# A change to a kernel

A Trainium2 kernel in Tile. Each change is traced through the code before it is run; then its result is given, and at the end why.

## The inputs

From the reference program:

~~~python
D_MODEL = 1024
BATCH = 1
SEQ = 256
DEPTH = 1
N_HEADS = 8
HEAD_DIM = 64
ATTN_WIDTH = N_HEADS * HEAD_DIM
MOBA_BLOCK = 256
MOBA_TOPK = 3
Q_CHUNK = 64
ROPE_THETA = 500000.0
ROT_DIM = HEAD_DIM // 4
CONV_GROUPS = 8
CONV_WIDTH = 512
CONV_K = 3
D_FF = 2816
FFN_CONV_K = 3
GATE_WIDTH = 2 * D_MODEL
IN_WIDTH = 3 * ATTN_WIDTH + 3 * CONV_WIDTH + GATE_WIDTH
DEEPNORM_ALPHA = (2.0 * DEPTH) ** 0.25
DEEPNORM_BETA = (8.0 * DEPTH) ** -0.25
LN_EPS = 1e-5
kernel_name = "hybrid_moba_shortconv_convffn_deepnorm"
_drawn_inputs = setup_inputs
def setup_inputs(seed: int = 0) -> dict:
    key = jax.random.key(seed)
    ks = jax.random.split(key, 16)
    f32 = jnp.float32
    nrm = lambda k, shape, s: jax.random.normal(k, shape, f32) * s
    return {
        "x": jax.random.normal(ks[0], (BATCH, SEQ, D_MODEL), f32),
        "positions": jnp.broadcast_to(jnp.arange(SEQ, dtype=jnp.int32), (BATCH, SEQ)),
        "w_in": nrm(ks[1], (DEPTH, D_MODEL, IN_WIDTH), D_MODEL ** -0.5),
        "b_gate": nrm(ks[2], (DEPTH, GATE_WIDTH), 0.1),
        "w_attn_out": nrm(ks[3], (DEPTH, ATTN_WIDTH, D_MODEL), ATTN_WIDTH ** -0.5),
        "conv_w_mix": nrm(ks[4], (DEPTH, CONV_K, CONV_WIDTH), CONV_K ** -0.5),
        "w_conv_out": nrm(ks[5], (DEPTH, CONV_WIDTH, D_MODEL), CONV_WIDTH ** -0.5),
        "w_o": nrm(ks[6], (DEPTH, D_MODEL, D_MODEL), DEEPNORM_BETA * D_MODEL ** -0.5),
        "ln1_g": 1.0 + nrm(ks[7], (DEPTH, D_MODEL), 0.02),
        "ln1_b": nrm(ks[8], (DEPTH, D_MODEL), 0.02),
        "w_up": nrm(ks[9], (DEPTH, D_MODEL, 2 * D_FF), D_MODEL ** -0.5),
        "conv_w_ffn": nrm(ks[10], (DEPTH, FFN_CONV_K, 2 * D_FF), FFN_CONV_K ** -0.5),
        "w_down": nrm(ks[11], (DEPTH, D_FF, D_MODEL), DEEPNORM_BETA * D_FF ** -0.5),
        "ln2_g": 1.0 + nrm(ks[12], (DEPTH, D_MODEL), 0.02),
        "ln2_b": nrm(ks[13], (DEPTH, D_MODEL), 0.02),
    }
def setup_inputs(seed=0):
    import zlib
    import numpy as np
    out = dict(_drawn_inputs(seed))
    spreads = {}
    factors = {'b_gate': 5.188, 'ln1_g': 2.749, 'ln1_b': 2.867, 'ln2_g': 2.891, 'ln2_b': 2.747}
    for name, (base, spread) in spreads.items():
        noise = np.random.default_rng([zlib.crc32(name.encode()), seed]).standard_normal(out[name].shape)
        drawn = base * np.exp(spread * noise) if base else spread * noise
        out[name] = __import__('jax').numpy.asarray(drawn.astype(out[name].dtype))
    for name, factor in factors.items():
        out[name] = (out[name] * factor).astype(out[name].dtype)
    return out
~~~

## The kernel

This version passes the check below. Parts that the changes do not touch are left out, as marked.

~~~python
import math
from contextlib import ExitStack
import concourse.bass as bass
import concourse.tile as tile
from concourse import mybir
from concourse._compat import with_exitstack
F32 = mybir.dt.float32
F32R = mybir.dt.float32r
BF16 = mybir.dt.bfloat16
I32 = mybir.dt.int32
AF = mybir.ActivationFunctionType
ALU = mybir.AluOpType
P = 128
S = 256
D = 1024
KT = D // P
H = 8
HD = 64
AW = 512
CW = 512
DFF = 2816
NP = DFF // P
ALPHA = 2.0 ** 0.25
EPS = 1e-5
SCALE = 1.0 / math.sqrt(HD)
NEG = -1e30
INV_FREQ = [1.0, 0.1939227432012558, 0.03760603070259094, 0.007292664609849453,
            0.0014142135623842478, 0.00027424818836152554, 5.318295734468848e-05,
            1.0313385246263351e-05]
TWO_PI = 6.283185307179586
PI_LO = 3.1415925
MAGIC = 12582912.0
def two_pi_parts(n, bits):
    parts, rest = [], TWO_PI
    for _ in range(n):
        e = math.floor(math.log2(rest))
        q = 2.0 ** (e - bits + 1)
        c = math.floor(rest / q) * q
        parts.append(c)
        rest -= c
    parts.append(rest)
    return parts
CHUNK = 1024
PIECES = {c: (0, 512, 1024) for c in (1, 3, 5)}
OFF_V, OFF_B, OFF_C, OFF_H, OFF_G = 2 * AW, 3 * AW, 3 * AW + CW, 3 * AW + 2 * CW, 3 * AW + 3 * CW
TAIL = 8
GATES = ((0, 0), (1, 0), (0, 1), (1, 1))
GROUPS = NP // 2
def ffn_order():
    order = []
    for c in range(1, GROUPS):
        order.append(("u", c))
        if c in DOWN_AFTER:
            order.append(("d", DOWN_AFTER.index(c)))
    done = sum(kind == "d" for kind, _ in order)
    return order + [("d", d) for d in range(done, GROUPS)]
DOWN_AFTER = (3, 5, 7, 9)
FFN_ORDER = ffn_order()
def plan():
    chunks, units, first = [], [], {}
    def chunk(*us):
        for k, n, blocks in us:
            assert k * n in (S, CHUNK)
            chunks.append([len(units)])
            units.append((len(units), 0, k, n, blocks))
    def mark(name):
        first[name] = len(units)
    def cols(w, c0):
        chunk(*[(8, P, [(w, 0, 8, c0 + u * P, c0 + (u + 1) * P)]) for u in range(2)])
    def rows(w, k):
        chunk(*[(1, D, [(w, k + u, k + u + 1, 0, D)]) for u in range(2)])
    mark("qk")
    for k in range(KT):
        chunk((1, S, [("xT", k, k + 1, 0, S)]), (2, 512, [("w_in", k, k + 1, 0, 1024)]))
    def wide(w, c0):
        for half in range(2):
            chunk(*[(2, 512, [(w, k, k + 2, c0, c0 + 512)]) for k in (4 * half, 4 * half + 2)])
# ... lines 78 to 90 left out
    for kind, c in [("u", 0)] + FFN_ORDER:
# ... lines 92 to 95 left out
        for half in range(2):
            chunk(*[(2, 512, [("w_up", k, k + 1, c0, c0 + 256)
                              for k in (4 * half + 2 * u, 4 * half + 2 * u + 1)
                              for c0 in (256 * c, DFF + 256 * c)]) for u in range(2)])
    return chunks, units, first
def transfers(chunks, units):
    out, at = [], 0
    for c, us in enumerate(chunks):
        end = units[us[-1]][1] + units[us[-1]][2] * units[us[-1]][3]
        cuts = PIECES.get(c, (0, end))
        assert cuts[-1] == end
        out.append([])
        for a, b in zip(cuts, cuts[1:]):
            out[c].append((a, b, at))
            at += P * (b - a)
    return out
@with_exitstack
def layer_kernel(ctx: ExitStack, tc: tile.TileContext, x, wpack, cpack, b_gate, ln1_g, ln1_b, ln2_g, ln2_b, out):
    nc = tc.nc
    cst = ctx.enter_context(tc.tile_pool(name="cst", bufs=1))
    big = ctx.enter_context(tc.tile_pool(name="big", bufs=1))
    wp = ctx.enter_context(tc.tile_pool(name="wp", bufs=1))
    tmp = ctx.enter_context(tc.tile_pool(name="tmp", bufs=1))
    psum = ctx.enter_context(tc.tile_pool(name="psum", bufs=4, space=bass.MemoryType.PSUM))
    single = ExitStack()
    ps_pool = single.enter_context(tc.tile_pool(name="ps", bufs=4, space=bass.MemoryType.PSUM))
    ctx.enter_context(tc.manual_schedule())
    def acc_bank(name):
        return psum.tile([P, 512], F32, tag="acc", name=name)
    def ps_bank(name):
        return ps_pool.tile([P, 512], F32, tag="ps", name=name)
    def scratch(shape, name, bufs=None, tag="scr"):
        return tmp.tile(shape, F32, tag=tag, name=name, bufs=bufs or 5)
    RAW_BUFS, HL_BUFS, PR_BUFS = 6, 9, 4
    TURN = nc.sync
    chunks, plan_units, U = plan()
    blocks = transfers(chunks, plan_units)
    units = [dict(chunk=c, off=off, shape=(k, n), h=None, l=None) for c, off, k, n, _ in plan_units]
    raws = []
    TN = {}
    HOMES = {U["wo"]: ("xT", 0, 2), U["wo"] + 1: ("xT", 1, 2), U["u", 0] + 3: ("e8", 0, 1)}
    def issue_dma(c):
        while len(raws) <= c and len(raws) < len(chunks):
            i = len(raws)
            if i < U[OFF_B] and i % 2 == 0:
                t = scratch([P, S], f"x{i // 2}")
            else:
                t = wp.tile([P, CHUNK], F32, tag="raw", name=f"raw{i}", bufs=RAW_BUFS)
            raws.append(t)
            for a, b, off in blocks[i]:
                nc.sync.dma_start(t[:, a:b], wpack[off:off + P * (b - a)].rearrange("(p n) -> p n", p=P))
    def order_for(u):
        c = u + RAW_BUFS - 1
        issue_dma(max(c, min(2 * c - u, U[OFF_B] - 1)) if u < U[OFF_B] else c)
    def alloc(u, part, tag):
        k, n = units[u]["shape"]
        home = HOMES.get(u)
        if home:
            tag, i, count = home
            if (tag, "w") not in TN:
                TN[tag, "w"] = big.tile([P, 2 * count, CHUNK], F32R, tag=tag, name=f"w_{tag}")
            units[u][part] = TN[tag, "w"][:, 2 * i + (part == "l")].rearrange("p (k n) -> p k n", k=k)
            return
        t = wp.tile([P, CHUNK + 2], F32R, tag=tag, name=f"{tag}{u}", bufs=HL_BUFS)
        units[u][part] = t[:, 0:k * n].rearrange("p (k n) -> p k n", k=k)
        units[u]["+" + part] = t
    def split_start(u):
        order_for(u)
        alloc(u, "h", "wh")
        alloc(u, "l", "wl")
    SUMS = {u: (e + 2 * (d - GROUPS)) % TAIL for d in range(GROUPS - TAIL // 2, GROUPS) for e in range(2) for u in [U["d", d] + e]}
    def split_h(u):
        order_for(u)
        alloc(u, "h", "wh")
        nc.scalar.activation(units[u]["h"], raw_of(u), AF.Copy)
        if u in SUMS:
            j = SUMS[u]
            nc.scalar.activation(scratch([P, 512], f"sum{j}"), raw_of(u)[:, 0, 512:1024], AF.Copy,
                                 accum_out=rowsum[:, j:j + 1])
    def split_l(u):
        alloc(u, "l", "wl")
        nc.vector.tensor_tensor(units[u]["l"], raw_of(u), units[u]["h"].bitcast(F32), op=ALU.subtract)
        if u in SUMS:
            j = SUMS[u]
            h, l = (units[u]["+" + part][:, CHUNK:CHUNK + 2] for part in "hl")
            both = rowsum[:, j:j + 1].to_broadcast([P, 2])
            nc.gpsimd.tensor_copy(h, both)
            nc.gpsimd.tensor_tensor(l, both, h.bitcast(F32), op=ALU.subtract)
    def raw_of(u):
        un = units[u]
        k, n = un["shape"]
        return raws[un["chunk"]][:, un["off"]:un["off"] + k * n].rearrange("p (k n) -> p k n", k=k)
    def split_part(u, k0, k1, eng=None):
        un = units[u]
        hl_split(un["h"][:, k0:k1], un["l"][:, k0:k1], raw_of(u)[:, k0:k1], eng)
    def split(u, eng=None):
        if u < len(units) and units[u]["h"] is None:
            split_start(u)
            split_part(u, 0, units[u]["shape"][0], eng)
    def hl_split(h, l, src, eng=None):
        nc.scalar.activation(h, src, AF.Copy)
        (eng or nc.vector).tensor_tensor(l, src, h.bitcast(F32), op=ALU.subtract)
    ones = nc.const_aps.tensor(1.0, [P, P], BF16)
    ident = cst.tile([P, P], F32, name="ident")
    nc.gpsimd.memset(ident, 0.0)
    nc.gpsimd.affine_select(out=ident, in_=ident, compare_op=ALU.not_equal, fill=1.0, base=0,
                            pattern=[[-1, P]], channel_multiplier=1)
    issue_dma(3)
    warm = ps_bank("warm")
    def warm_up(n):
        for i in range(n):
            nc.tensor.matmul(warm[:, 0:P], ones, ones, start=True, stop=True)
    warm_up(34)
    mask = tmp.tile([P, 512], F32, tag="gb", name="mask", bufs=2)
    nc.gpsimd.memset(mask[:, 0:384], 0.0)
    nc.gpsimd.affine_select(out=mask[:, 256:384], in_=mask[:, 256:384], compare_op=ALU.is_ge, fill=NEG, base=0,
                            pattern=[[-1, P]], channel_multiplier=1)
    nc.gpsimd.affine_select(out=mask[:, 0:128], in_=mask[:, 0:128], compare_op=ALU.is_ge, fill=NEG, base=0,
                            pattern=[[-1, P]], channel_multiplier=1)
    MASK = [mask[:, 0:128], mask[:, 128:384]]
    PCOL = [slice(0, 128), slice(128, 384)]
    neghalf = cst.tile([P, 1], F32, name="neghalf")
    nc.gpsimd.memset(neghalf, -0.5)
    neghalf2 = cst.tile([P, 1], F32, name="neghalf2")
    rowsum = cst.tile([P, TAIL + 2], F32, name="rowsum")
    mean = cst.tile([P, 4], F32, name="mean")
    invf = cst.tile([P, 8], F32, name="invf")
    for i, f in enumerate(INV_FREQ):
        nc.gpsimd.memset(invf[:, i:i + 1], f)
    consts = cst.tile([P, 146], F32, name="consts")
    posi = consts[:, 144:146].bitcast(I32)
    xT = big.tile([P, KT, 2, S], F32R, tag="xT", name="xT")
    xh, xl = xT[:, :, 0], xT[:, :, 1]
    def w_ffn(tap, j):
        return consts[:, tap * 44 + j:tap * 44 + j + 1]
    def w_mix(tap, j):
        return consts[:, 132 + tap * 4 + j:133 + tap * 4 + j]
    cs = cst.tile([P, 2, 2, 8], F32, name="cs")
    RT = {}
    def rope_tables(step):
        if step == 0:
            posf = cst.tile([P, 2], F32, name="posf")
            nc.vector.tensor_copy(posf, posi)
            RT["a"] = taps[0][:, 0, 1:17].rearrange("p (t f) -> p t f", t=2)
            nc.vector.tensor_tensor(RT["a"], posf[:, :, None].to_broadcast([P, 2, 8]),
                                    invf[:, None, :].to_broadcast([P, 2, 8]), op=ALU.mult)
            RT["n"], RT["r"] = (taps[0][:, 0, c:c + 32].rearrange("p (i t f) -> p i t f", i=2, t=2) for c in (17, 49))
        ang, n, r = RT["a"], RT["n"], RT["r"]
        parts = two_pi_parts(6, 4)
        if step == 0:
            for f, ph in ((0, 0.25), (1, 0.0)):
                nc.vector.tensor_scalar(n[:, f], ang, 1.0 / TWO_PI, ph, op0=ALU.mult, op1=ALU.add)
            nc.vector.tensor_scalar(n, n, MAGIC, MAGIC, op0=ALU.add, op1=ALU.subtract)
        elif step == 1:
            for f in range(2):
                nc.vector.scalar_tensor_tensor(r[:, f], n[:, f], -parts[0], ang, op0=ALU.mult, op1=ALU.add)
            for c in parts[1:3]:
                nc.vector.scalar_tensor_tensor(r, n, -c, r, op0=ALU.mult, op1=ALU.add)
        else:
            for c in parts[3:]:
                nc.vector.scalar_tensor_tensor(r, n, -c, r, op0=ALU.mult, op1=ALU.add)
            nc.vector.tensor_scalar(r[:, 0], r[:, 0], math.pi / 2, None, op0=ALU.add)
            nc.vector.tensor_scalar(r, r, PI_LO, -PI_LO, op0=ALU.min, op1=ALU.max)
            nc.scalar.activation(cs, r, AF.Sin)
    def mm3(o, ah, al, bh, bl, start, stop):
        nc.tensor.matmul(o, ah, bh, start=start, stop=False)
        nc.tensor.matmul(o, ah, bl, start=False, stop=False)
        nc.tensor.matmul(o, al, bh, start=False, stop=stop)
    def unit_rows(u, k0, banks, ah, al, first, last, ts=(0, 1)):
        un = units[u]
        nk = un["shape"][0]
        for t in ts:
            for k in range(nk):
                mm3(banks[t], ah[:, k0 + k, t * P:(t + 1) * P], al[:, k0 + k, t * P:(t + 1) * P],
                    un["h"][:, k, :], un["l"][:, k, :], first and k == 0, last and k == nk - 1)
    def unit_cols(u, o, bh, bl, n0=0):
        un = units[u]
        nk = un["shape"][0]
        for k in range(nk):
            wh, wl = un["h"][:, k, n0:n0 + P], un["l"][:, k, n0:n0 + P]
            nc.tensor.matmul(o, wh, bh[:, k, :], start=k == 0, stop=False)
            nc.tensor.matmul(o, wh, bl[:, k, :], start=False, stop=False)
            nc.tensor.matmul(o, wl, bh[:, k, :], start=False, stop=k == nk - 1)
    def unit_cols_wide(u, bank, b):
        un = units[u]
        nk = un["h"].shape[1]
        for k in range(nk):
            nc.tensor.matmul(bank, un["h"][:, k, :], b[:, k].rearrange("p a s -> p (a s)"), start=k == 0, stop=False)
        for k in range(nk):
            nc.tensor.matmul(bank[:, 0:S], un["l"][:, k, :], b[:, k, 0], start=False, stop=k == nk - 1)
    LA = 4
    cur = {"u": 0}
    def ahead(u):
        for v in range(cur["u"], u + LA + 1):
            split(v)
        cur["u"] = max(cur["u"], u + LA + 1)
    QUADS = P // 32
    turned = ctx.enter_context(tc.tile_pool(name="turned", bufs=2, space=bass.MemoryType.DRAM))
    taps = [cst.tile([P, 2, S + 1], F32, name=f"tap{r}") for r in range(2)]
    second = tmp.tile([P, S + 1], F32, tag="z", name="second", bufs=1)
    for tap in taps:
        nc.gpsimd.memset(tap[:, :, 0:1], 0.0)
    nc.gpsimd.memset(second[:, 0:1], 0.0)
    def rows_of(x):
        return x.rearrange("p (b i) -> p b i", i=32)
    def turn512(out, rows):
        nc.vector.transpose(out.rearrange("p q g i -> p g q i"), rows.rearrange("p (g q j) -> p g q j", g=4, j=32))
    qk = big.tile([P, 2, 2, AW], F32, tag="rows", name="qk")
    qks = big.tile([P, 2, QUADS, 2, 4, 32], F32, tag="x", name="qks")
    qkT = big.tile([P, 2, KT, S], F32R, tag="b16", name="qkT")
    vpt = big.tile([P, 3584], F32R, tag="c16", name="vpt")
    vp = vpt[:, 0:2048].rearrange("p (t g e d) -> p t g e d", t=2, g=4, e=4)
    PT = [vpt[:, 2048:3584].rearrange("p (a j n) -> p a j n", a=2, j=2)]
    aT = big.tile([P, 2, 4, S], F32R, tag="d8", name="aT")
    yT = big.tile([P, 2, 4, S], F32R, tag="e8", name="yT")
    def rope(t):
        xv = qk[:, t].rearrange("p a (h d) -> p (a h) d", d=HD)[:, :, 0:16].rearrange("p h (i f) -> p h i f", i=2)
        a = scratch([P, 16, 2, 8], f"ra{t}")
        b = scratch([P, 16, 2, 8], f"rb{t}")
        co = cs[:, 0, t][:, None, None, :].to_broadcast([P, 16, 2, 8])
        si = cs[:, 1, t][:, None, None, :].to_broadcast([P, 16, 2, 8])
        nc.vector.tensor_tensor(a, xv, co, op=ALU.mult)
        nc.vector.tensor_tensor(b, xv, si, op=ALU.mult)
        nc.vector.tensor_tensor(xv[:, :, 0, :], a[:, :, 0, :], b[:, :, 1, :], op=ALU.subtract)
        nc.vector.tensor_tensor(xv[:, :, 1, :], a[:, :, 1, :], b[:, :, 0, :], op=ALU.add)
    def qk_turn(t):
        for a in range(2):
            turn512(qks[:, t, :, a], qk[:, t, a])
    def qk_write(t):
        if t == 0:
            TN["qkd"] = turned.tile([P, 2, QUADS, 256], F32, tag="qk", name="qkd", bufs=1)
        for b in range(QUADS):
            nc.sync.dma_start(TN["qkd"].rearrange("(q j) t b r -> j t b q r", q=QUADS)[:, t, b],
                              qks[32 * b:32 * b + 32, t].rearrange("j q a g i -> j q (a g i)"))
    def qk_read():
        land = TN["qkl"] = big.tile([P, 2, QUADS, KT, 32], F32, tag="rows", name="qkl")
        nc.sync.dma_start(land.rearrange("p t b f i -> p (t b f i)"), TN["qkd"].rearrange("p t b r -> p (t b r)"))
    def qkl(n):
        return TN["qkl"].rearrange("p t b f i -> p f (t b) i")[:, 2 * n:2 * n + 2]
    def qk_part(a, n):
        return qkT[:, a, 2 * n:2 * n + 2, :].rearrange("p f (b i) -> p f b i", i=32)
    def qk_high(n):
        nc.scalar.activation(qk_part(0, n), qkl(n), AF.Copy)
    def qk_low(n):
        nc.vector.tensor_tensor(qk_part(1, n), qkl(n), qk_part(0, n).bitcast(F32), op=ALU.subtract)
    SB, SM, PR = {}, {}, {}
    def scores(ps):
        for p in ps:
            SB[p] = [ps_bank(f"s{p}_{j}") for j in range(2)]
        for p in ps:
            for t in range(2):
                n = (t + 1) * P
                for a, b in ((0, 0), (0, 1), (1, 0)):
                    for j in range(2):
                        hs = slice(j * HD, (j + 1) * HD)
                        nc.tensor.matmul(SB[p][j][:, t * 256:t * 256 + n], qkT[hs, a, p, t * P:(t + 1) * P],
                                         qkT[hs, b, 4 + p, 0:n], start=a + b == 0, stop=a == 1)
    def masked(p, t):
        if t == 0:
            SM[p] = (scratch([P, 2, 384], f"sm{p}", tag="pr", bufs=PR_BUFS),
                     tmp.tile([P, 16], F32, tag="st", name=f"st{p}", bufs=4))
        sm, st = SM[p]
        for j in range(2):
            nc.vector.tensor_tensor_reduce(
                out=sm[:, j, PCOL[t]], in0=SB[p][j][:, t * 256:t * 256 + P * (t + 1)], in1=MASK[t], scale=SCALE,
                scalar=-3.0e38, op0=ALU.add, op1=ALU.max, accum_out=st[:, 2 * t + j:2 * t + j + 1])
        if t == 1:
            nc.vector.tensor_scalar(st[:, 4:8], st[:, 0:4], -1.0, None, op0=ALU.mult)
    def exps(p):
        sm, st = SM[p]
        for t in range(2):
            for j in range(2):
                i = 2 * t + j
                nc.scalar.activation(sm[:, j, PCOL[t]], sm[:, j, PCOL[t]], AF.Exp, bias=st[:, 4 + i:5 + i],
                                     accum_out=st[:, 8 + i:9 + i])
        PR[p] = (sm, st)
    def normalize(p):
        pr, st = PR[p]
        for t in range(2):
            for j in range(2):
                i = 2 * t + j
                nc.scalar.activation(pr[:, j, PCOL[t]], pr[:, j, PCOL[t]], AF.Copy, scale=st[:, 12 + i:13 + i])
    def inverse(p):
        st = PR[p][1]
        nc.vector.reciprocal(st[:, 12:16], st[:, 8:12])
    def probs_turn(p):
        pr = PR[p][0]
        stg = scratch([P, QUADS, 6, 32], f"ps{p}", tag="ps", bufs=2)
        nc.vector.transpose(stg.rearrange("p q m i -> p m q i"),
                            pr.rearrange("p j n -> p (j n)").rearrange("p (m q i) -> p m q i", q=QUADS, i=32))
        TN["ps", p] = stg
    def probs_write(p):
        d = turned.tile([P, QUADS, 192], F32, tag="pt", name=f"pd{p}")
        TN["pd", p] = d
        nc.sync.dma_start(d, TN.pop(("ps", p)).rearrange("p q m i -> p q (m i)"))
    def probs_read(p):
        land = PR.pop(p)[0].rearrange("p j n -> p (j n)").rearrange("p (b m i) -> p b m i", b=QUADS, i=32)
        d = TN.pop(("pd", p))
        for q in range(QUADS):
            nc.sync.dma_start(land[32 * q:32 * q + 32].rearrange("j b m i -> j b (m i)"),
                              d.rearrange("(b j) q r -> j b q r", b=QUADS)[:, :, q])
        TN["pl", p] = land.rearrange("p b m i -> p m b i")
    def probs_part(p, a):
        return PT[p % 3][:, a].rearrange("p j (m b i) -> p (j m) b i", m=3, i=32)
    def probs_high(p):
        if 0 < p < 3:
            PT.append(big.tile([P, 2, 2, 384], F32R, tag=("x", "rows")[p - 1], name=f"PT{p}"))
        nc.scalar.activation(probs_part(p, 0), TN["pl", p], AF.Copy)
    def probs_low(p):
        nc.vector.tensor_tensor(probs_part(p, 1), TN.pop(("pl", p)), probs_part(p, 0).bitcast(F32), op=ALU.subtract)
    def attend(p):
        PR[p, "o"] = [ps_bank(f"av{p}_{j}") for j in range(2)]
        for j in range(2):
            b = PR[p, "o"][j]
            v = [vp[:, t, p, 2 * j:2 * j + 2].rearrange("p e d -> p (e d)") for t in range(2)]
            nc.tensor.matmul(b.rearrange("p (a q) -> p a q", a=2), v[0], PT[p % 3][:, :, j, 0:256], start=True, stop=False)
            nc.tensor.matmul(b.rearrange("p (a q) -> p a q", a=2)[:, :, 128:256], v[1], PT[p % 3][:, :, j, 256:384],
                             start=False, stop=True)
    def attend_act(p):
        PR[p, "c"] = scratch([P, 2, S], f"ac{p}")
        for j in range(2):
            hs, ls = slice(j * HD, (j + 1) * HD), slice((1 - j) * HD, (2 - j) * HD)
            nc.scalar.activation(PR[p, "c"][hs, 0], PR[p, "o"][j][hs, S:2 * S], AF.Copy)
            nc.scalar.activation(PR[p, "c"][hs, 1], PR[p, "o"][j][ls, 0:S], AF.Copy)
    def attend_dve(p):
        c = PR[p, "c"]
        for j in range(2):
            hs = slice(j * HD, (j + 1) * HD)
            nc.vector.tensor_tensor(c[hs, 0], PR[p, "o"][j][hs, 0:S], c[hs, 0], op=ALU.add)
        nc.gpsimd.tensor_tensor(c[:, 0], c[:, 0], c[:, 1], op=ALU.add)
    def attend_high(p):
        nc.scalar.activation(aT[:, 0, p, :], PR[p, "c"][:, 0], AF.Copy)
    def attend_low(p):
        nc.vector.tensor_tensor(aT[:, 1, p, :], PR.pop((p, "c"))[:, 0], aT[:, 0, p, :].bitcast(F32), op=ALU.subtract)
    tasks, ended, pending = [], {}, []
    QK_LATE = 3
    def task(name, needs, act=None, dve=None, cost=0.0, pe=None):
        tasks.append((name, needs, act, dve, cost, pe))
# ... lines 434 to 459 left out
    def evac_rows(i, banks):
        for t in range(2):
            nc.scalar.activation(qk[:, t, i, :], banks[t], AF.Copy)
    def v_high(t):
        nc.scalar.activation(vp[:, t, :, 0:4:3], GB["v"][t].rearrange("p (g e d) -> p g e d", g=4, e=2), AF.Copy)
    def v_low(t):
        nc.vector.tensor_tensor(vp[:, t, :, 1:3], GB["v"][t].rearrange("p (g e d) -> p g e d", g=4, e=2),
                                vp[:, t, :, 0:4:3].bitcast(F32), op=ALU.subtract)
    C0 = U[OFF_B]
    def x_split(k):
        hl_split(xh[:, k, :], xl[:, k, :], raws[2 * k])
    def qk_split(k):
        if k < KT:
            x_split(k)
            u = U["qk"] + 2 * k + 1
            if k < 3:
                split_start(u)
                split_part(u, 0, 1)
                split_part(u, 1, 2)
            split(u)
    banks = [[acc_bank(f"{m}{t}") for t in range(2)] for m in "qk"]
    def qk_passes(k, m, ts, ps):
        un = units[U["qk"] + 2 * k + 1]
        wh, wl = un["h"][:, m, :], un["l"][:, m, :]
        for t in ts:
            for p in ps:
                nc.tensor.matmul(banks[m][t], (xl if p == 2 else xh)[:, k, t * P:(t + 1) * P], wl if p == 1 else wh,
                                 start=k == 0 and p == 0, stop=k == KT - 1 and p == 2)
# ... lines 488 to 511 left out
    CB = {}
    def conv_h_act():
        CB["h"] = [scratch([P, CW], f"ch{t}") for t in range(2)]
        for t in range(2):
            nc.scalar.activation(CB["h"][t], GB["h"][t], AF.Copy)
    def conv_z(t):
        z = CB["h"][t]
        nc.vector.tensor_tensor(z, GB["c"][t], z, op=ALU.mult)
        turn512(CB["s"][:, 0, t], z)
    def conv_b(t):
        if t == 0:
            CB["s"] = big.tile([P, 2, 2, QUADS, 4, 32], F32, tag="x", name="convs")
        turn512(CB["s"][:, 1, t], GB["b"][t])
    def conv_write(n):
        d = turned.tile([2, P, 512], F32, tag="cv", name=f"cvd{n}")
        CB["d", n] = d
        nc.sync.dma_start(d.rearrange("t p n -> p t n"), CB["s"][:, n].rearrange("p t q g i -> p t (q g i)"))
    def conv_read(n):
        if n == 1:
            CB["l"] = big.tile([P, 2, 2 * QUADS, 4, 32], F32, tag="rows", name="convl")
        dv = CB.pop(("d", n)).rearrange("t (b j) (q r) -> j (t b) q r", b=QUADS, q=QUADS)
        for q in range(QUADS):
            nc.sync.dma_start(CB["l"][32 * q:32 * q + 32, n].rearrange("j b g i -> j b (g i)"), dv[:, :, q])
    def mix_act(g):
        nc.scalar.activation(rows_of(taps[g % 2][:, 0, 1:S + 1]), CB["l"][:, 0, :, g], AF.Copy, scale=w_mix(0, g))
    def mix_dve(g):
        z, sec = CB["l"][:, 0, :, g], second
        nc.vector.scalar_tensor_tensor(rows_of(sec[:, 1:S + 1]), z, w_mix(1, g), rows_of(taps[g % 2][:, 0, 0:S]),
                                       op0=ALU.mult, op1=ALU.add)
        nc.vector.scalar_tensor_tensor(z, z, w_mix(2, g), rows_of(sec[:, 0:S]), op0=ALU.mult, op1=ALU.add)
    def mix_pool(g):
        z = CB["l"][:, 0, :, g]
        nc.gpsimd.tensor_tensor(z, z, CB["l"][:, 1, :, g], op=ALU.mult)
    def mix_high(h):
        nc.scalar.activation(yT[:, 0, 2 * h:2 * h + 2].rearrange("p g (b i) -> p g b i", i=32),
                             CB["l"][:, 0].rearrange("p b g i -> p g b i")[:, 2 * h:2 * h + 2], AF.Copy)
    def mix_low(h):
        part = [yT[:, a, 2 * h:2 * h + 2].rearrange("p g (b i) -> p g b i", i=32) for a in range(2)]
        nc.vector.tensor_tensor(part[1], CB["l"][:, 0].rearrange("p b g i -> p g b i")[:, 2 * h:2 * h + 2],
                                part[0].bitcast(F32), op=ALU.subtract)
    GB = {}
    gates = None
    def gate_bias(i):
        branch, half = GATES[i]
        GB["b", i] = tmp.tile([P, 512], F32, tag="gb", name=f"gb{i}", bufs=2)
        nc.sync.dma_start(GB["b", i], bass.AP(tensor=b_gate.tensor, offset=b_gate.offset + branch * D + half * 512,
                                              ap=[[0, P], [1, 512]]))
    def gate_dve(i, t):
        nc.vector.tensor_tensor(gates[:, i, t], GB["g", i][t], GB["b", i], op=ALU.add)
    def gate_act(i, t):
        nc.scalar.activation(gates[:, i, t], gates[:, i, t], AF.Sigmoid)
    def rope_turn(t):
        rope(t)
        qk_turn(t)
        qk_write(t)
    MX = {}
    def mix_conv(t, n):
        g = gates[:, 2 * n + 1, t]
        nc.vector.tensor_tensor(g, g, GB["co", t, n], op=ALU.mult)
    def mix_attn(t, n):
        g, c = gates[:, 2 * n, t], gates[:, 2 * n + 1, t]
        nc.vector.tensor_tensor(g, g, GB["ao", t, n], op=ALU.mult)
    def mix_add(t, n):
        g, c = gates[:, 2 * n, t], gates[:, 2 * n + 1, t]
        (nc.vector if t and n else nc.gpsimd).tensor_tensor(g, g, c, op=ALU.add)
    def mix_turn(t, n):
        g = gates[:, 2 * n, t]
        MX["s", t, n] = scratch([P, QUADS, 4, 32], f"ms{t}{n}")
        turn512(MX["s", t, n], g)
    def mix_write(t, n):
        MX["d", t, n] = turned.tile([P, 512], F32, tag="mx", name=f"md{t}{n}")
        nc.sync.dma_start(MX["d", t, n], MX.pop(("s", t, n)).rearrange("p q g i -> p (q g i)"))
    def mix_read(t, n):
        land = MX["l", t, n] = scratch([P, QUADS, 4, 32], f"ml{t}{n}")
        d = MX.pop(("d", t, n)).rearrange("(b j) (q r) -> j b q r", b=QUADS, q=QUADS)
        for q in range(QUADS):
            nc.sync.dma_start(land[32 * q:32 * q + 32].rearrange("j b g i -> j b (g i)"), d[:, :, q])
    def mT_part(a, t, n):
        return mT[:, a, 4 * n:4 * n + 4, t * P:(t + 1) * P].rearrange("p g (b i) -> p g b i", i=32)
    def mixed(t, n):
        nc.scalar.activation(mT_part(0, t, n), MX["l", t, n].rearrange("p b g i -> p g b i"), AF.Copy)
        nc.vector.tensor_tensor(mT_part(1, t, n), MX.pop(("l", t, n)).rearrange("p b g i -> p g b i"),
                                mT_part(0, t, n).bitcast(F32), op=ALU.subtract)
    def load_ln1(c, i):
        TN["ln1", c, i] = scratch([P, 512], f"ln1{c}{i}", tag="pr", bufs=PR_BUFS)
        g = (ln1_g, ln1_b)[i]
        nc.gpsimd.dma_start(TN["ln1", c, i], bass.AP(tensor=g.tensor, offset=g.offset + 512 * c, ap=[[0, P], [1, 512]]))
    def load_x(t):
        if t == 0:
            TN["x"] = big.tile([P, 2, D], F32, tag="x", name="xr")
        nc.sync.dma_start(TN["x"][:, t], x[0, t * P:(t + 1) * P])
    LATE = dict(cy=((0, 1), (4, 6)), ay=((2, 3), (5, 7)), ma=((2, 3), (5, 7)), mt=((3, 4), (6, 7)), mw=((4, 5), (7, 8)),
                mr=((5, 6), (8, 9)))
    def late_task(name, early, late=None):
        for t in range(2):
            for n in range(2):
                gate = [(("gg", 2 * n + (name == "cy"), t), 0)] if name in ("cy", "ay") else []
                task((name, t, n), [(("late", LATE[name][t][n]), 0)] + gate, early and (lambda t=t, n=n: early(t, n)),
                     late and (lambda t=t, n=n: late(t, n)))
# ... lines 611 to 670 left out
    def mid_ahead(k):
        la = LA + max(0, min(2, (k - 8) // 4))
        while done["h"] < min(k + la + 2, MID):
            split_h(C0 + done["h"])
            done["h"] += 1
        while done["l"] < min(k + la + 1, MID):
            split_l(C0 + done["l"])
            done["l"] += 1
    def mid_slot(k, budget=1.6):
        step(k, budget, mid_ahead)
    ended["start"] = 0
    MID = U["co", 0] + 8 - C0
# ... lines 683 to 690 left out
    gates = big.tile([P, 4, 2, 512], F32, tag="b16", name="gates")
# ... lines 692 to 700 left out
    mT = big.tile([P, 2, KT, S], F32R, tag="c16", name="mT")
    Y0 = U["co", 0] - C0
    SPLITS = {2: (9,), 3: (10,), 4: (11,), 5: (12, 13), 6: (14,), 7: (15,), 8: (16, 17), 9: (18, 19), 10: (20,)}
    def late_ahead(k):
        mid_ahead(k)
        for j in SPLITS.get(k - Y0, ()):
            split_h(U["co", 0] - 1 + j)
        for j in SPLITS.get(k - Y0, ()):
            split_l(U["co", 0] - 1 + j)
    def late_slot(k):
        ended["late", k - Y0] = k
        step(k, 9, late_ahead)
# ... lines 713 to 716 left out
    OUTPUTS = [(nm, 0, n) for nm in ("co", "ao") for n in range(2)] + [(nm, 1, n) for n in range(2) for nm in ("co", "ao")]
    for nm, t, n in OUTPUTS:
        src = yT if nm == "co" else aT
        bank = GB[nm, t, n] = (acc_bank if nm == "co" else ps_bank)(f"{nm}{t}{n}")
        for c in range(2):
            unit_rows(U[nm, n] + c, 2 * c, {t: bank}, src[:, 0], src[:, 1], c == 0, c == 1, ts=(t,))
# ... lines 723 to 725 left out
    def norm_stats(r, stats, pieces):
        mv = tmp.tile([P, 4], F32, tag="mv", name="mv", bufs=4)
        nc.vector.bn_aggr(mv[:, 0:2], stats[:, 0:pieces, :])
        nc.gpsimd.tensor_tensor(mv[:, 3:4], mv[:, 1:2], neghalf, op=ALU.pow)
        return mv
    def norm_apply(o, r, mv, g, b):
        nc.vector.scalar_tensor_tensor(o, r, mv[:, 0:1], g, op0=ALU.subtract, op1=ALU.mult)
        nc.vector.scalar_tensor_tensor(o, o, mv[:, 3:4], b, op0=ALU.mult, op1=ALU.add)
    def norm_second(r, mv, ln, cs):
        nc.vector.scalar_tensor_tensor(r[:, cs], r[:, cs], mv[:, 3:4], ln[:, 1, cs], op0=ALU.mult, op1=ALU.add)
    def norm_first(r, mv, ln, cs):
        nc.vector.scalar_tensor_tensor(r[:, cs], r[:, cs], mv[:, 0:1], ln[:, 0, cs], op0=ALU.subtract, op1=ALU.mult)
    x1 = big.tile([P, 2, D], F32, tag="d8", name="x1")
    x1T = big.tile([P, KT, 2, S], F32R, tag="xT", name="x1T")
    def residual(t, nh, bank, res, r, stats, piece, c0, c1):
        nc.vector.scalar_tensor_tensor(r[:, c0:c1], res[:, t, c0:c1], ALPHA, bank[:, c0 - nh * 512:c1 - nh * 512],
                                       op0=ALU.mult, op1=ALU.add)
        nc.vector.bn_stats(stats[:, piece, :], r[:, c0:c1])
        if piece == 0:
            nc.vector.tensor_scalar(stats[:, 0, 2:3], stats[:, 0, 2:3], EPS * D, None, op0=ALU.add)
    def norm1(t, r, stats):
        mv = norm_stats(r, stats, 2)
        for c in range(2):
            cc = slice(c * 512, (c + 1) * 512)
            norm_apply(x1[:, t, cc], r[:, cc], mv, TN["ln1", c, 0], TN["ln1", c, 1])
    def wo_rows(ks, t, banks, nhs=(0, 1)):
        for ps in ((0, 1), (2,)):
            for k in ks:
                un = units[U["wo"] + k]
                for nh in nhs:
                    for p in ps:
                        nc.tensor.matmul(banks[nh], mT[:, p // 2, k, t * P:(t + 1) * P],
                                         un["hl"[p % 2]][:, 0, nh * 512:(nh + 1) * 512],
                                         start=k == 0 and p == 0, stop=k == 7 and p == 2)
    xr = TN["x"]
    r1 = [xr[:, t] for t in range(2)]
    st1 = [tmp.tile([P, 4, 6], F32, tag="stats", name=f"stats{t}", bufs=2) for t in range(2)]
# ... lines 763 to 773 left out
    for c in range(2):
        wo_rows((2 * c, 2 * c + 1), 1, banks)
        if c == 0:
            split(U["u", 0] + 1)
            split(U["u", 0] + 2)
        else:
            split(U["u", 0] + 3)
        step(k, 9, lambda k: None)
        k += 1
    step(k, 9, lambda k: None)
    assert not tasks, [t[0] for t in tasks]
    wo_rows(range(4, 8), 1, banks, (0,))
    def x1_transpose(t, cs=(0, 1)):
        for c in cs:
            b = ps_bank(f"x1t{t}{c}")
            for j in range(4):
                nc.tensor.transpose(b[:, j * P:(j + 1) * P], x1[:, t, (4 * c + j) * P:(4 * c + j + 1) * P], ident)
            hl_split(x1T[:, 4 * c:4 * c + 4, 0, t * P:(t + 1) * P], x1T[:, 4 * c:4 * c + 4, 1, t * P:(t + 1) * P],
                     b.rearrange("p (j t) -> p j t", j=4))
    def load_ln2():
        TN["ln2"] = big.tile([P, 2, D], F32, tag="e8", name="ln2")
        for i, g in enumerate((ln2_g, ln2_b)):
            nc.gpsimd.dma_start(TN["ln2"][:, i, :], bass.AP(tensor=g.tensor, offset=g.offset, ap=[[0, P], [1, D]]))
    FT = {}
    def f_tile(i):
        g = i // 8
        if g not in FT:
            FT[g] = big.tile([P, 8, 2, S], F32R, tag=("b16", "c16", "b16")[g], name=f"f{g}")
        return FT[g][:, i % 8]
    stg = big.tile([P, 2, 2, QUADS, 4, 32], F32, tag="rows", name="stg")
    uts = big.tile([P, 2, 2 * QUADS, 4, 32], F32, tag="x", name="uts")
    UT, FF, DR, reads = {}, {}, {}, {}
    def exchange(c):
        d = turned.tile([2, P, 512], F32, tag="u", name=f"ud{c}")
        UT[c] = uts[:, c % 2]
        DR[c] = d
        TURN.dma_start(d.rearrange("t p n -> p t n"), stg[:, c % 2].rearrange("p t q g i -> p t (q g i)"))
    def collect(c):
        dv = DR.pop(c).rearrange("t (b j) (q r) -> j (t b) q r", b=QUADS, q=QUADS)
        for q in range(QUADS):
            TURN.dma_start(UT[c][32 * q:32 * q + 32].rearrange("j b g i -> j b (g i)"), dv[:, :, q])
    def unit_of(i, a):
        return UT[i // 2][:, :, 2 * a + i % 2, :]
    def conv_act(i, a):
        j = a * NP + i
        nc.scalar.activation(rows_of(taps[i % 2][:, a, 1:S + 1]), unit_of(i, a), AF.Copy, scale=w_ffn(0, j))
    def conv_dve(i, a):
        j = a * NP + i
        first, sec = taps[i % 2][:, a], second
        if a == 0:
            FF["c", i] = scratch([P, 2, S], f"fc{i}", tag="pr", bufs=PR_BUFS)
        nc.vector.scalar_tensor_tensor(rows_of(sec[:, 1:S + 1]), unit_of(i, a), w_ffn(1, j), rows_of(first[:, 0:S]),
                                       op0=ALU.mult, op1=ALU.add)
        nc.vector.scalar_tensor_tensor(rows_of(FF["c", i][:, a]), unit_of(i, a), w_ffn(2, j), rows_of(sec[:, 0:S]),
                                       op0=ALU.mult, op1=ALU.add)
    def glu_act(i):
        FF["s", i] = scratch([P, S], f"fs{i}")
        nc.scalar.activation(FF["s", i], FF["c", i][:, 0], AF.Silu)
    def glu_dve(i):
        FF["f", i] = scratch([P, S], f"ff{i}")
        nc.gpsimd.tensor_tensor(FF["f", i], FF.pop(("s", i)), FF.pop(("c", i))[:, 1], op=ALU.mult)
    def high_act(i):
        nc.scalar.activation(f_tile(i)[:, 0, :], FF["f", i], AF.Copy)
    def low_dve(i):
        ft = f_tile(i)
        nc.vector.tensor_tensor(ft[:, 1, :], FF.pop(("f", i)), ft[:, 0, :].bitcast(F32), op=ALU.subtract)
    def take(k, budget):
        out, used = [], set()
        for item in list(pending):
            if budget > 0 and item[0] <= k and item[1] not in used:
                used.add(item[1])
                out.append(item)
                pending.remove(item)
                budget -= item[2]
        return out
    def release(c, at):
        for e in range(2):
            i = 2 * c + e
            for a in range(2):
                pending.append((at, i, 1.0, lambda i=i, a=a: conv_act(i, a), lambda i=i, a=a: conv_dve(i, a)))
            pending.append((at, i, 0.45, lambda i=i: glu_act(i), lambda i=i: glu_dve(i)))
            pending.append((at, i, 0.45, lambda i=i: high_act(i), lambda i=i: low_dve(i)))
# ... lines 856 to 862 left out
    def up0_rows(t):
        bank = acc_bank("up0_1") if t else ps_bank("up0_0")
        for c in range(4):
            if t == 0 and c == 3:
                x1_transpose(1, (0,))
            unit_rows(u0 + c, 2 * c, {t: bank}, x1T[:, :, 0], x1T[:, :, 1], c == 0, c == 3, ts=(t,))
        return bank
    b0 = up0_rows(0)
    x1_transpose(1, (1,))
# ... lines 872 to 877 left out
    exchange(0)
    reads[0] = 0
    release(0, 4)
    single.close()
    pairs = ctx.enter_context(tc.tile_pool(name="pairs", bufs=2, space=bass.MemoryType.PSUM))
    def ps_pair(name):
        return pairs.tile([P, 2, 512], F32, tag="pair", name=name)
    dacc = [[acc_bank(f"d{t}{nh}") for nh in range(2)] for t in range(2)]
    def down(i, ts=(0, 1), nhs=(0, 1)):
        un = units[U["d", i // 2] + i % 2]
        ft = f_tile(i)
        for t in ts:
            for nh in nhs:
                mm3(dacc[t][nh], ft[:, 0, t * P:(t + 1) * P], ft[:, 1, t * P:(t + 1) * P],
                    un["h"][:, 0, nh * 512:(nh + 1) * 512], un["l"][:, 0, nh * 512:(nh + 1) * 512],
                    i == 0, i == NP - 1 or (t == 1 and nh == 1 and i == NP - TAIL - 1))
    def down_part(i, bank, c):
        un = units[U["d", i // 2] + i % 2]
        n = 256 + 2 * (c == 3)
        fh, fl = (f_tile(i)[:, a, P:2 * P] for a in range(2))
        wh, wl = (un["+" + part][:, c * 256:c * 256 + n] for part in "hl")
        for a, b in ((fh, wh), (fh, wl), (fl, wh)):
            nc.tensor.matmul(bank[:, 0:n], a, b, start=False, stop=i == NP - 1 and a is fl, skip_group_check=True)
    seq = []
    for kind, c in FFN_ORDER:
        if kind == "u":
            seq += [("u", (c, h), U["u", c] + h) for h in range(4)]
        else:
            seq += [("d" if 2 * c < NP - TAIL else "t", 2 * c + e, U["d", c] + e) for e in range(2)]
    done = {"h": cur["u"] - seq[0][2], "l": cur["u"] - seq[0][2]}
    def slot(k, budget=1.5):
        if k in reads:
            collect(reads.pop(k))
        items = take(k, budget)
        for item in items:
            item[3]()
        la = LA if k < 20 else LA + 1
        while done["h"] < min(len(seq), k + la + 2):
            split_h(seq[done["h"]][2])
# ... lines 917 to 923 left out
    for k, (kind, i, u) in enumerate(seq[:tail_from]):
        if k == 2:
            load_ln2()
        if kind == "u":
# ... lines 928 to 931 left out
            if h == 3:
# ... lines 933 to 936 left out
                release(c, k + 5)
        else:
            down(i)
        slot(k, 0.5 if kind == "u" and i[1] == 3 else 1.5)
    ln2 = TN["ln2"]
    last = {}
    def finish(t):
        r = x1[:, t]
        stats = tmp.tile([P, 4, 6], F32, tag="stats", name=f"rstats{t}", bufs=2)
        if t == 0:
            for k in range(TAIL):
                down(NP - TAIL + k, (t,))
                slot(tail_from + k, 2.0)
            assert not pending
            for c in range(2, 4):
                last[c] = ps_pair(f"e{c}")[:, 0]
                nc.vector.scalar_tensor_tensor(last[c][:, 0:256], x1[:, 1, c * 256:c * 256 + 256], ALPHA,
                                               dacc[1][1][:, c * 256 - 512:c * 256 - 256], op0=ALU.mult, op1=ALU.add)
                nc.scalar.activation(scratch([P, 256], f"half{c}"), last[c][:, 0:256], AF.Copy,
                                     accum_out=rowsum[:, TAIL + c - 2:TAIL + c - 1])
            nc.vector.tensor_tensor(last[3][:, 256:258], rowsum[:, TAIL:TAIL + 1].to_broadcast([P, 2]),
                                    rowsum[:, TAIL + 1:TAIL + 2].to_broadcast([P, 2]), op=ALU.add)
            for nh in range(2):
                residual(t, nh, dacc[t][nh], x1, r, stats, nh, nh * 512, nh * 512 + 512)
        else:
            for i in range(NP - TAIL, NP):
                down(i, (t,), (0,))
            for c in range(2):
                residual(t, 0, dacc[t][0], x1, r, stats, c, c * 256, c * 256 + 256)
            nc.vector.bn_aggr(mean[:, 0:2], stats[:, 0:2, :])
            nc.vector.tensor_scalar(mean[:, 2:3], mean[:, 0:1], 0.5, None, op0=ALU.mult)
            for c in (3, 2):
                cc = slice(c * 256, c * 256 + 256)
                for i in range(NP - TAIL, NP):
                    down_part(i, last[c], c)
                if c == 3:
                    nc.vector.scalar_tensor_tensor(mean[:, 3:4], last[3][:, 256:257], 1.0 / D, mean[:, 2:3], op0=ALU.mult, op1=ALU.add)
                    norm_first(r, mean[:, 3:4], ln2, slice(0, 512))
                    nc.vector.scalar_tensor_tensor(r[:, cc], last[c][:, 0:256], mean[:, 3:4], ln2[:, 0, cc], op0=ALU.subtract, op1=ALU.mult)
                nc.vector.bn_stats(stats[:, c, :], last[c][:, 0:256])
        mv = norm_stats(r, stats, 2 if t == 0 else 4)
        if t == 0:
            for c in range(2):
                cc = slice(c * 512, (c + 1) * 512)
                norm_apply(r[:, cc], r[:, cc], mv, ln2[:, 0, cc], ln2[:, 1, cc])
                nc.sync.dma_start(out[0, t * P:(t + 1) * P, cc], r[:, cc])
            return
        nc.vector.scalar_tensor_tensor(r[:, 512:768], last[2][:, 0:256], mean[:, 3:4], ln2[:, 0, 512:768],
                                       op0=ALU.subtract, op1=ALU.mult)
        for cc, queue in ((slice(0, 640), nc.sync), (slice(640, D), nc.scalar)):
            norm_second(r, mv, ln2, cc)
            queue.dma_start(out[0, t * P:(t + 1) * P, cc], r[:, cc])
    for t in range(2):
        finish(t)
_INS = ['x', 'b_gate', 'ln1_g', 'ln1_b', 'ln2_g', 'ln2_b']
def packed(inputs):
    import numpy as np
    f = {k: np.asarray(v) for k, v in inputs.items()}
    mats = dict(xT=f["x"][0].T, w_in=f["w_in"][0], ao=f["w_attn_out"][0], co=f["w_conv_out"][0], w_o=f["w_o"][0],
                w_up=f["w_up"][0], w_dn=f["w_down"][0])
    chunks, units, _ = plan()
    rows = np.zeros((len(chunks), P, CHUNK), np.float32)
    for c, off, k, n, blocks in units:
        for w, k0, k1, c0, c1 in blocks:
            m = (k1 - k0) * (c1 - c0)
            rows[c, :, off:off + m] = mats[w][k0 * P:k1 * P, c0:c1].reshape(k1 - k0, P, c1 - c0).transpose(1, 0, 2).reshape(P, m)
            off += m
    wpack = np.concatenate([rows[c, :, a:b].ravel() for c, cuts in enumerate(transfers(chunks, units)) for a, b, _ in cuts])
    cpack = np.concatenate([f["conv_w_ffn"][0].reshape(3, 2 * NP, P).transpose(2, 0, 1).reshape(P, 6 * NP),
                            f["conv_w_mix"][0].reshape(3, 4, P).transpose(2, 0, 1).reshape(P, 12),
                            f["positions"][0].astype(np.int32).reshape(2, P).T.copy().view(np.float32)], axis=1)
    return dict(wpack=wpack, cpack=np.ascontiguousarray(cpack))
def kernel(**inputs):
    import numpy as np
# ... lines 1011 to 1014 left out
    for name, a in {**{n: np.ascontiguousarray(inputs[n]) for n in _INS}, **packed(inputs)}.items():
        arrays[f"in_{name}"] = a
        aps[name] = nc.dram_tensor(f"in_{name}", a.shape, mybir.dt.from_np(a.dtype), kind="ExternalInput").ap()
    o = nc.dram_tensor("out_0", (1, S, D), F32, kind="ExternalOutput").ap()
    with tile.TileContext(nc) as tc:
        layer_kernel(tc, *(aps[n] for n in ("x", "wpack", "cpack", "b_gate", "ln1_g", "ln1_b", "ln2_g", "ln2_b")), o)
    r = run_bass_kernel_spmd(nc, [arrays], core_ids=[0])
    return r.results[0]["out_0"]
~~~

## The check

Each version is built for the chip and then run in the instruction-level simulator with its race detector on. The run must end, and the outputs must be finite and agree with the reference within bounds. A version can fail by a data race, a semaphore race, a deadlock, NaN or inf, wrong values, a read of memory that it has not written, or a refusal by the build. The simulator fills memory that was never written with NaN and refuses most reads of bytes that still belong to an earlier tile. Tile gives a tile its slot at its first write; tiles of one tag take their slots in the order in which the code first writes them, while other ready work may be reordered; a deadlock over slots is found when the kernel is built.

## Change 1, to the kernel above

~~~diff
--- before.py
+++ after.py
@@ -156,31 +156,36 @@
                 TN[tag, "w"] = big.tile([P, 2 * count, CHUNK], F32R, tag=tag, name=f"w_{tag}")
             units[u][part] = TN[tag, "w"][:, 2 * i + (part == "l")].rearrange("p (k n) -> p k n", k=k)
             return
-        t = wp.tile([P, CHUNK + 2], F32R, tag=tag, name=f"{tag}{u}", bufs=HL_BUFS)
-        units[u][part] = t[:, 0:k * n].rearrange("p (k n) -> p k n", k=k)
-        units[u]["+" + part] = t
+        units[u][part] = wp.tile([P, k, n], F32R, tag=tag, name=f"{tag}{u}", bufs=HL_BUFS)
+        if u in SUMS:
+            units[u]["+" + part] = ends_home(SUMS[u], part)
+    SUMS = {U["d", GROUPS - TAIL // 2] + j: j for j in range(TAIL)}
+    def ends_home(j, part):
+        if j == 0:
+            return tmp.tile([P, 512], F32R, tag="gb", name=f"end{part}", bufs=2)[:, 0:258]
+        if "ends" not in TN:
+            TN["ends"] = big.tile([P, TAIL - 1, 2, 272], F32R, tag="xT", name="ends")
+        return TN["ends"][:, j - 1, int(part == "l"), 0:258]
     def split_start(u):
         order_for(u)
         alloc(u, "h", "wh")
         alloc(u, "l", "wl")
-    SUMS = {u: (e + 2 * (d - GROUPS)) % TAIL for d in range(GROUPS - TAIL // 2, GROUPS) for e in range(2) for u in [U["d", d] + e]}
     def split_h(u):
         order_for(u)
         alloc(u, "h", "wh")
         nc.scalar.activation(units[u]["h"], raw_of(u), AF.Copy)
         if u in SUMS:
-            j = SUMS[u]
-            nc.scalar.activation(scratch([P, 512], f"sum{j}"), raw_of(u)[:, 0, 512:1024], AF.Copy,
-                                 accum_out=rowsum[:, j:j + 1])
+            j, end = SUMS[u], units[u]["+h"]
+            nc.scalar.activation(scratch([P, 512], f"sum{j}"), raw_of(u)[:, 0, 512:1024], AF.Copy, accum_out=sums[:, j:j + 1])
+            nc.scalar.activation(end[:, 0:256], raw_of(u)[:, 0, 768:1024], AF.Copy)
     def split_l(u):
         alloc(u, "l", "wl")
         nc.vector.tensor_tensor(units[u]["l"], raw_of(u), units[u]["h"].bitcast(F32), op=ALU.subtract)
         if u in SUMS:
-            j = SUMS[u]
-            h, l = (units[u]["+" + part][:, CHUNK:CHUNK + 2] for part in "hl")
-            both = rowsum[:, j:j + 1].to_broadcast([P, 2])
-            nc.gpsimd.tensor_copy(h, both)
-            nc.gpsimd.tensor_tensor(l, both, h.bitcast(F32), op=ALU.subtract)
+            h, l, both = units[u]["+h"], units[u]["+l"], sums[:, SUMS[u]:SUMS[u] + 1].to_broadcast([P, 2])
+            nc.vector.tensor_tensor(l[:, 0:256], raw_of(u)[:, 0, 768:1024], h[:, 0:256].bitcast(F32), op=ALU.subtract)
+            nc.gpsimd.tensor_copy(h[:, 256:258], both)
+            nc.gpsimd.tensor_tensor(l[:, 256:258], both, h[:, 256:258].bitcast(F32), op=ALU.subtract)
     def raw_of(u):
         un = units[u]
         k, n = un["shape"]
@@ -196,6 +201,8 @@
         nc.scalar.activation(h, src, AF.Copy)
         (eng or nc.vector).tensor_tensor(l, src, h.bitcast(F32), op=ALU.subtract)
     ones = nc.const_aps.tensor(1.0, [P, P], BF16)
+    sums = cst.tile([P, 64], F32, name="sums")
+    mean = sums[:, TAIL + 2:TAIL + 6]
     ident = cst.tile([P, P], F32, name="ident")
     nc.gpsimd.memset(ident, 0.0)
     nc.gpsimd.affine_select(out=ident, in_=ident, compare_op=ALU.not_equal, fill=1.0, base=0,
@@ -217,8 +224,6 @@
     neghalf = cst.tile([P, 1], F32, name="neghalf")
     nc.gpsimd.memset(neghalf, -0.5)
     neghalf2 = cst.tile([P, 1], F32, name="neghalf2")
-    rowsum = cst.tile([P, TAIL + 2], F32, name="rowsum")
-    mean = cst.tile([P, 4], F32, name="mean")
     invf = cst.tile([P, 8], F32, name="invf")
     for i, f in enumerate(INV_FREQ):
         nc.gpsimd.memset(invf[:, i:i + 1], f)
@@ -236,10 +241,11 @@
         if step == 0:
             posf = cst.tile([P, 2], F32, name="posf")
             nc.vector.tensor_copy(posf, posi)
-            RT["a"] = taps[0][:, 0, 1:17].rearrange("p (t f) -> p t f", t=2)
+            RT["a"] = cst.tile([P, 2, 8], F32, name="ang")
             nc.vector.tensor_tensor(RT["a"], posf[:, :, None].to_broadcast([P, 2, 8]),
                                     invf[:, None, :].to_broadcast([P, 2, 8]), op=ALU.mult)
-            RT["n"], RT["r"] = (taps[0][:, 0, c:c + 32].rearrange("p (i t f) -> p i t f", i=2, t=2) for c in (17, 49))
+            RT["n"] = cst.tile([P, 2, 2, 8], F32, name="nrev")
+            RT["r"] = cst.tile([P, 2, 2, 8], F32, name="rrem")
         ang, n, r = RT["a"], RT["n"], RT["r"]
         parts = two_pi_parts(6, 4)
         if step == 0:
@@ -893,9 +899,9 @@
                     i == 0, i == NP - 1 or (t == 1 and nh == 1 and i == NP - TAIL - 1))
     def down_part(i, bank, c):
         un = units[U["d", i // 2] + i % 2]
-        n = 256 + 2 * (c == 3)
         fh, fl = (f_tile(i)[:, a, P:2 * P] for a in range(2))
-        wh, wl = (un["+" + part][:, c * 256:c * 256 + n] for part in "hl")
+        n = 258 if c == 3 else 256
+        wh, wl = (un["+" + part] if c == 3 else un[part][:, 0, c * 256:(c + 1) * 256] for part in "hl")
         for a, b in ((fh, wh), (fh, wl), (fl, wh)):
             nc.tensor.matmul(bank[:, 0:n], a, b, start=False, stop=i == NP - 1 and a is fl, skip_group_check=True)
     seq = []
@@ -953,9 +959,9 @@
                 nc.vector.scalar_tensor_tensor(last[c][:, 0:256], x1[:, 1, c * 256:c * 256 + 256], ALPHA,
                                                dacc[1][1][:, c * 256 - 512:c * 256 - 256], op0=ALU.mult, op1=ALU.add)
                 nc.scalar.activation(scratch([P, 256], f"half{c}"), last[c][:, 0:256], AF.Copy,
-                                     accum_out=rowsum[:, TAIL + c - 2:TAIL + c - 1])
-            nc.vector.tensor_tensor(last[3][:, 256:258], rowsum[:, TAIL:TAIL + 1].to_broadcast([P, 2]),
-                                    rowsum[:, TAIL + 1:TAIL + 2].to_broadcast([P, 2]), op=ALU.add)
+                                     accum_out=sums[:, TAIL + c - 2:TAIL + c - 1])
+            nc.vector.tensor_tensor(last[3][:, 256:258], sums[:, TAIL:TAIL + 1].to_broadcast([P, 2]),
+                                    sums[:, TAIL + 1:TAIL + 2].to_broadcast([P, 2]), op=ALU.add)
             for nh in range(2):
                 residual(t, nh, dacc[t][nh], x1, r, stats, nh, nh * 512, nh * 512 + 512)
         else:
@@ -969,11 +975,11 @@
                 cc = slice(c * 256, c * 256 + 256)
                 for i in range(NP - TAIL, NP):
                     down_part(i, last[c], c)
+                nc.vector.bn_stats(stats[:, c, :], last[c][:, 0:256])
                 if c == 3:
                     nc.vector.scalar_tensor_tensor(mean[:, 3:4], last[3][:, 256:257], 1.0 / D, mean[:, 2:3], op0=ALU.mult, op1=ALU.add)
                     norm_first(r, mean[:, 3:4], ln2, slice(0, 512))
                     nc.vector.scalar_tensor_tensor(r[:, cc], last[c][:, 0:256], mean[:, 3:4], ln2[:, 0, cc], op0=ALU.subtract, op1=ALU.mult)
-                nc.vector.bn_stats(stats[:, c, :], last[c][:, 0:256])
         mv = norm_stats(r, stats, 2 if t == 0 else 4)
         if t == 0:
             for c in range(2):
~~~

### Trace

1. The diff, hunk by hunk.
 - `alloc`: `wh`/`wl` tiles become `[P, k, n]` rather than `[P, CHUNK + 2]`. Units in `SUMS` get a separate "+" operand from `ends_home`: tag `gb` for j = 0, one `xT`-tagged tile `ends` `[P, 7, 2, 272]` for the rest.
 - `SUMS` is rebuilt as `U["d", 7] + j`.
 - `split_h`/`split_l` fill columns 0:256 (ACT, DVE) and 256:258 (Pool) of the "+" operand.
 - `rowsum` and `mean` become parts of `sums` `[P, 64]`.
 - The rope temporaries leave `taps[0]` for three `cst` tiles.
 - `down_part` takes the "+" operand for c = 3 and the plain unit for c = 2.
 - `finish` uses `sums` and moves one `bn_stats` earlier.

2. Are the new `SUMS` keys the old ones? GROUPS = 11 and TAIL = 8. `DOWN_AFTER` puts d0..d3 after u3, u5, u7 and u9, and the `done` count in `ffn_order` appends d4..d10 after u10. `rows` makes two units per d, so d7..d10 follow one another: U["d",7]+0 .. +7. The old formula gave d = 7, e = 0: -8 % 8 = 0; d = 8, e = 1: -5 % 8 = 3; d = 10, e = 1: -1 % 8 = 7. The new j values are 0, 3 and 7. They agree, provided the left-out marks at lines 92 to 95 sit where the other uses of `U["d", c] + e` put them.

3. Are names bound in time? `alloc` uses `SUMS` and `ends_home` only when called. `TN`, `U` and `sums` are bound before the first `issue_dma(3)` and any split. `rowsum` has no printed use left. The untagged `cst` tiles `ang`, `nrev` and `rrem` have distinct names; `taps` already makes two live untagged tiles by name in this bufs=1 pool. Closed.

4. Do readers accept the new unit shape? `un["h"][:, k, :]`, `[:, k, n0:n0+P]` and `.shape[1]` see `[P, k, n]` as before. Sizes are 2×512 and 1×1024, both 4096 bytes. `split_l` calls `.bitcast` on the whole tile. Whole tiles are already passed to engines (`cs`) and rearranged (`b.rearrange`), but no printed line bitcasts one; a small residual risk.

5. When does `ends` take the `xT` slot? It needs 7·2·272·4 = 15232 bytes and the slot has 16384. The tag's order is xT, `w_xT` (HOMES), x1T, ends, with bufs=1, so the first write must wait for the last read of x1T. `seq` has 40 u entries and 22 d entries, 62 in all. u10 fills 44..47, d4..d6 48..53, and d7 starts at 54. `slot(k)` splits high parts while index < k + la + 2, la = 5 for k ≥ 20. Index 55 (j = 1, the first user of `ends`) is reached at k = 49: 55 < 56. At k = 47 the bound is 54, so index 53 is the last.

6. Could that wait close a cycle? The ACT write for index 55 waits on PE work for units through 47. Index 47 was split high by k = 41, and the evacuations of u10's banks stand before slot 49 in the program. The up body itself (928 to 931) is left out, as are 917 to 923, but the printed loop handles each `seq` item before its `slot`. PE therefore needs nothing that ACT issues after the waiting write. All eight tail units come after every printed x1T use. No cycle.

7. Tag `gb` for j = 0: bufs=2 and 2048-byte tiles, first written in the order mask, gb0..gb3, endh, endl. Index 54 is split high at k = 48. The `GB["b", i]` readers are `gate_dve` tasks, and `assert not tasks` is passed before the FFN loop. Both slots are free by then, and nothing later uses the tag in printed lines. Closed.

8. Is every byte of the "+" operand written before `down_part` reads it? For j = 3, part h is `ends[:, 2, 0, 0:258]`. ACT writes 0:256 from raw columns 768:1024, Pool writes 256:258 from `sums[:, 3:4]`. Part l gets 0:256 from DVE and 256:258 from Pool. The next operand starts 272 columns on, so there is no overlap. `down_part` for c = 3 reads 0:258: exactly these. For c = 2 it reads `un[part][:, 0, 512:768]`, written by the ordinary split. The old operand was columns 768:1026 with the same contents, so the values match.

9. Do new readers disturb raw slots? The extra ACT and DVE reads of `raw_of(u)` sit beside existing ones in the same calls. Tile's dependency tracking adds them to the raw tile's accessors. The waiting DMA is then released one instruction later by the same engines, so no new order arises.

10. Engine legality: Pool touches only `sums` and "+" tiles, all SBUF; the Trainium skill's PSUM page forbids it PSUM. DVE's subtract has two SBUF inputs, both starting at partition 0, so no mixed-quadrant hazard from the Vector page. The 258-column matmul output is 1032 bytes, inside one 2 KiB bank. These matmuls still use `start=False` on `last[c]`, whose contents and bit history this diff leaves alone.

11. `sums`: columns 0..7 are row sums, 8 and 9 the `half` sums, 10..13 `mean`. Writers are `accum_out` for 0..9, `bn_aggr` for 10:12, then `mean[:, 2:3]` and `mean[:, 3:4]`. No column has two roles, and every read follows its writer. The 50 unused columns are never read.

12. `bn_stats` for c = 3 now precedes the `mean[:, 3:4]` work. It reads `last[3][:, 0:256]`, complete after the eight `down_part` calls, and writes `stats[:, 3]`. The three displaced instructions write `mean` and `r`, and none alters `last[3]` or `stats`. For c = 2 nothing moves. `norm_stats` still sees four pieces.

13. Rope: `ang` holds 2·8, `nrev` and `rrem` 2·2·8, matching the old views. Step 0 writes `ang` and `n`, and step 1 writes `r` before it is read. `taps` columns 1: are filled by `mix_act` and `conv_act` before use, and column 0 by the memset.

14. Space: `cst` grows by 576 - 56 = 520 bytes, while 18 `wh`/`wl` tiles shrink by 8 bytes each, 144. The net is +376 unpadded. No full total is made here; the unpadded growth is small.

15. Weighing: no printed line leads to a fault. The riskiest new access is the first write of `ends` into x1T's slot. It is closed by `while done["h"] < min(len(seq), k + la + 2)`, which reaches index 55 only at k = 49, after the last up unit. What remains is space and whole-tile `.bitcast`. The forecast is that the version passes.

Verdict before the run: it passes the check (chance of passing: 88 in 100).

### Result

The version passed the check. It also gave the right result on a Trainium2 chip.

## Why change 1 passed

A near version read memory that it had not written, or went out of bounds:

~~~text
RuntimeError: Attempt to read data for sbuf tensor wh122_3068 (id: 494) accessed memory that's potentially conflicting with
  - wh113_2847 (line 159, id: 456)
~~~

From that version to this one:

~~~diff
--- before.py
+++ after.py
@@ -174,25 +174,17 @@
         order_for(u)
         alloc(u, "h", "wh")
-        if u not in SUMS:
-            nc.scalar.activation(units[u]["h"], raw_of(u), AF.Copy)
-            return
-        j = SUMS[u]
-        raw, h, end = raw_of(u)[:, 0], units[u]["h"][:, 0], units[u]["+h"]
-        nc.scalar.activation(h[:, 0:768], raw[:, 0:768], AF.Copy)
-        nc.scalar.activation(end[:, 0:256], raw[:, 768:1024], AF.Copy)
-        nc.scalar.activation(scratch([P, 512], f"sum{j}"), raw[:, 512:1024], AF.Copy, accum_out=sums[:, j:j + 1])
+        nc.scalar.activation(units[u]["h"], raw_of(u), AF.Copy)
+        if u in SUMS:
+            j, end = SUMS[u], units[u]["+h"]
+            nc.scalar.activation(scratch([P, 512], f"sum{j}"), raw_of(u)[:, 0, 512:1024], AF.Copy, accum_out=sums[:, j:j + 1])
+            nc.scalar.activation(end[:, 0:256], raw_of(u)[:, 0, 768:1024], AF.Copy)
     def split_l(u):
         alloc(u, "l", "wl")
-        if u not in SUMS:
-            nc.vector.tensor_tensor(units[u]["l"], raw_of(u), units[u]["h"].bitcast(F32), op=ALU.subtract)
-            return
-        j = SUMS[u]
-        raw, h, l = raw_of(u)[:, 0], units[u]["h"][:, 0], units[u]["l"][:, 0]
-        eh, el = units[u]["+h"], units[u]["+l"]
-        nc.vector.tensor_tensor(l[:, 0:768], raw[:, 0:768], h[:, 0:768].bitcast(F32), op=ALU.subtract)
-        nc.vector.tensor_tensor(el[:, 0:256], raw[:, 768:1024], eh[:, 0:256].bitcast(F32), op=ALU.subtract)
-        both = sums[:, j:j + 1].to_broadcast([P, 2])
-        nc.gpsimd.tensor_copy(eh[:, 256:258], both)
-        nc.gpsimd.tensor_tensor(el[:, 256:258], both, eh[:, 256:258].bitcast(F32), op=ALU.subtract)
+        nc.vector.tensor_tensor(units[u]["l"], raw_of(u), units[u]["h"].bitcast(F32), op=ALU.subtract)
+        if u in SUMS:
+            h, l, both = units[u]["+h"], units[u]["+l"], sums[:, SUMS[u]:SUMS[u] + 1].to_broadcast([P, 2])
+            nc.vector.tensor_tensor(l[:, 0:256], raw_of(u)[:, 0, 768:1024], h[:, 0:256].bitcast(F32), op=ALU.subtract)
+            nc.gpsimd.tensor_copy(h[:, 256:258], both)
+            nc.gpsimd.tensor_tensor(l[:, 256:258], both, h[:, 256:258].bitcast(F32), op=ALU.subtract)
     def raw_of(u):
         un = units[u]
~~~

The place most easily broken is columns 768:1024 of the plain `wh`/`wl` tiles of the tail units. The new "+" operand repeats those columns for `down_part` at c = 3, so writing them in the plain tile looks redundant. They have another reader: in `finish(0)`, `down(NP - TAIL + k, (t,))` runs both halves, and for nh = 1 it reads `un["h"][:, 0, nh * 512:(nh + 1) * 512]`, columns 512:1024, and the same of `l`.

`nc.scalar.activation(units[u]["h"], raw_of(u), AF.Copy)` and the whole-tile subtract in `split_l` fill them; the copy into `end` comes in addition.

The near version wrote only `h[:, 0:768]` and `l[:, 0:768]`, sending 768:1024 to `eh`/`el` alone. Its message reports a read of `wh122_3068` meeting bytes of `wh113_2847`: nine units apart, and `HL_BUFS` is 9, so the slot's earlier tile still held the unwritten quarter. The message does not name the reading instruction; likely it is the nh = 1 matmul of the t = 0 pass.

The rule, a tile must write the bytes that are read from it, since most reads of bytes that still belong to an earlier tile are refused, comes from the check as stated and the message. The chip run gave the right result.

The trace in hindsight. The forecast was right. The trace closed the risk only in part: step 4 listed readers of the plain unit and step 8 covered the readers in `down_part`, c = 2 at 512:768 and c = 3 in the "+" operand, but none named `down` at t = 0 reading 512:1024. Step 15 ranked the wait of `ends` on x1T as riskiest; its numbers recount (15232 of 16384 bytes, index 55 first reached at k = 49). The pass settles the doubts over whole-tile `.bitcast` and space. Steps 2 and 6 leaned on left-out lines (92 to 95; 928 to 931 and 917 to 923) and said so.

To carry over. When part of an operand gets a second home, list every reader of the first home, other row passes included, and check that the columns they read are still written there.
